# A change to a kernel

A Trainium2 kernel in raw Bass. Each change is traced through the code before it is run; then its result is given, and at the end why.

## The inputs

From the reference program:

~~~python
D_MODEL = 1024
BATCH = 1
SEQ = 256
DEPTH = 2
BLOCK = 128
EPS = 1e-6
NEG = -1e30
MLA_HEADS = 8
MLA_Q_RANK = 256
MLA_KV_RANK = 128
MLA_NOPE = 64
MLA_ROPE = 32
MLA_V = 64
MLA_WIDTH = MLA_HEADS * MLA_V
ROPE_THETA = 10000.0
SWA_HEADS = 8
SWA_KV_HEADS = 2
SWA_GROUP = SWA_HEADS // SWA_KV_HEADS
SWA_HEAD_DIM = 64
SWA_WINDOW = 128
SWA_WIDTH = SWA_HEADS * SWA_HEAD_DIM
SWA_KV_WIDTH = SWA_KV_HEADS * SWA_HEAD_DIM
DIFF_HEADS = 4
DIFF_HEAD_DIM = 64
DIFF_WIDTH = DIFF_HEADS * 2 * DIFF_HEAD_DIM
REL_BUCKETS = 32
REL_MAX_DIST = 128
REL_HEADS = SWA_HEADS + DIFF_HEADS
N_BRANCH = 3
IN_SPLITS = (MLA_Q_RANK, MLA_KV_RANK, MLA_ROPE, MLA_WIDTH,
             SWA_WIDTH, SWA_KV_WIDTH, SWA_KV_WIDTH, SWA_WIDTH,
             DIFF_WIDTH, DIFF_WIDTH, DIFF_WIDTH, DIFF_WIDTH,
             N_BRANCH * D_MODEL)
IN_COLS = sum(IN_SPLITS)
N_EVEN = (DEPTH + 1) // 2
N_ODD = DEPTH // 2
LRU_WIDTH = D_MODEL // 2
LRU_BLOCKS = 8
LRU_BLOCK = LRU_WIDTH // LRU_BLOCKS
TOP_K = 2
def setup_inputs(seed=0):
    out = dict(first_inputs(seed))
    for name, value in second_inputs(seed + 1).items():
        if name != "x":
            out[name + "_2"] = value
    return out
def setup_inputs(seed=0):
    import zlib
    import numpy as np
    out = dict(_drawn_inputs(seed))
    spreads = {}
    factors = {'g_q': 4.65,
     'sink': 8.0,
     'norm_mix_2': 2.936,
     'norm_ffn_2': 2.77,
     'norm_final_2': 8.11,
     'ev_ga_b_2': 8.0,
     'ev_gx_b_2': 8.0,
     'ev_f_b_2': 15.131,
     'od_gate_b_2': 5.156,
     'od_head_norm_2': 4.667}
    for name, (base, spread) in spreads.items():
        noise = np.random.default_rng([zlib.crc32(name.encode()), seed]).standard_normal(out[name].shape)
        drawn = base * np.exp(spread * noise) if base else spread * noise
        out[name] = __import__('jax').numpy.asarray(drawn.astype(out[name].dtype))
    for name, factor in factors.items():
        out[name] = (out[name] * factor).astype(out[name].dtype)
    return out
~~~

## The kernel

This version passes the check below. Parts that the changes do not touch are left out, as marked.

~~~python
from contextlib import ExitStack
import numpy as np
import concourse.bass as bass
from concourse import mybir
F32 = mybir.dt.float32
F32R = mybir.dt.float32r
I32 = mybir.dt.int32
U32 = mybir.dt.uint32
ALU = mybir.AluOpType
ACT = mybir.ActivationFunctionType
AX_X = mybir.AxisListType.X
P = 128
EPS = 1e-6
NEG = -1e30
HEAD = 64
ROPE = 32
# ... lines 17 to 47 left out
    before = (j < i)
# ... lines 49 to 56 left out
    def tick(self, sem, *step, by=1):
        self.counts[sem.name] = self.counts.get(sem.name, 0) + by
        self.counts[(sem.name, *step)] = self.counts[sem.name]
        return by
    def when(self, sem, *step):
        return self.known.get((sem.name, *step), 1)
def two_blocks(nc, A, C, out, known):
    _, S, D = A["x"].shape
    L = A["w_in"].shape[0]
    KD, NT = D // P, S // P
# ... lines 67 to 70 left out
    tick, when = ticks.tick, ticks.when
# ... lines 72 to 94 left out
    PIECE, PIECES = KD * P, 4
    with ExitStack() as over:
# ... lines 97 to 100 left out
        left_hi, left_lo = (sb("left_" + n, KD, S, dt=F32R, within=over) for n in ("hi", "lo"))
# ... lines 102 to 137 left out
    sq_flat = sb("sq", KD * S, within=dense)
    probs = split(sq_flat, 4, NT, S)
    sq = split(sq_flat, KD, S)
# ... lines 141 to 166 left out
    before, iota = mean[256], mean[128]
# ... lines 168 to 213 left out
    gq, gk, glog = place(4, S), place(4, S), place(4, S)
    gv = place(NT, 1024)
# ... lines 216 to 221 left out
    lr = place(S)
# ... lines 223 to 226 left out
    gz, go = place(8, S), place(8, S)
# ... lines 228 to 232 left out
    vec_at, rows = {}, []
# ... lines 234 to 245 left out
    def vec(name, i, n=1):
        a = vec_at[name] + i
        return vecs[:, a:a + n]
# ... lines 249 to 274 left out
    rtok = few(8)
# ... lines 276 to 285 left out
    psum_ready = sem("psum_ready")
    act_step, dve_step, ada_step = sem("act_step"), sem("dve_step"), sem("ada_step")
    weighted_step = sem("weighted_step")
    x_ready, h_ready, sq_ready, rstd_ready = sem("x_ready"), sem("h_ready"), sem("sq_ready"), sem("rstd_ready")
    upper_ready, lower_ready = sem("upper_ready"), sem("lower_ready")
    h_upper_ready, h_split = sem("h_upper_ready"), sem("h_split")
    left_hi_ready, left_ready = sem("left_hi_ready"), sem("left_ready")
    piece_hi_ready, piece_ready = sem("piece_hi_ready"), sem("piece_ready")
    lame_ready, root_ready = sem("lame_ready"), sem("root_ready")
    rstd_row = sem("rstd_row")
    vecs_ready, mod_ready, const_ready = sem("vecs_ready"), sem("mod_ready"), sem("const_ready")
    ada_ready, modsum_ready = sem("ada_ready"), sem("modsum_ready")
    scaled_rows = sem("scaled_rows")
    proj_ready, sum_turned, prob_scaled = sem("proj_ready"), sem("sum_turned"), sem("prob_scaled")
    tanh_ready, modrow_ready, c_in = sem("tanh_ready"), sem("modrow_ready"), sem("c_in")
    z_ready, cn_ready, rope_ready = sem("z_ready"), sem("cn_ready"), sem("rope_ready")
# ... lines 302 to 321 left out
    def item(key, src, shape=None, copies=None):
# ... lines 323 to 339 left out
    ADA_UNITS = [u for _, u in ADA_LATER.items()]
    ADA_SLOW = [u for _, u in ADA_SPREAD.items()]
# ... lines 342 to 349 left out
        if (key, l) in ADA_LATER:
# ... lines 351 to 359 left out
        for key, a, b in edges:
# ... lines 361 to 405 left out
    for n, key in enumerate(EVEN_IN):
# ... lines 407 to 417 left out
    for n, key in enumerate(ODD_IN):
# ... lines 419 to 429 left out
        for key in [(name, l) for name in names] + [("gcols", l, i) for i in range(12)] + \
# ... lines 431 to 435 left out
        key, j = uppers[n]
# ... lines 437 to 457 left out
        key, j = pieces[n]
# ... lines 459 to 463 left out
    def wrote(*key):
        tick(psum_ready, *key)
        return 1
    def psum(eng, *key):
        eng.wait_ge(psum_ready, when(psum_ready, *key))
        return bank[known.get(("bank", *key), 0)]
# ... lines 470 to 484 left out
    SCALE = {"a": float(HEAD + ROPE) ** -0.5, "b": HEAD ** -0.5, "c": HEAD ** -0.5, "f": HEAD ** -0.5}
# ... lines 486 to 562 left out
    def _(pe):
# ... lines 564 to 566 left out
        def claim(group, key, freed_by, *step):
            n = order[group][turn[group] % 4]
            turn[group] += 1
            if n in busy:
                pe.wait_ge(busy[n][0], busy[n][1])
            busy[n] = (freed_by, when(freed_by, *step))
            ticks.counts[("bank", *key)] = n
            return bank[n]
# ... lines 575 to 580 left out
        def chunk(key, group, freed_by, step, K, left, right, cols=S, rows=P, base=0, fresh=None):
            b = claim(group, key, freed_by, *step)
            for k in range(K):
                if fresh:
                    pe.wait_ge(h_ready, when(h_ready, *fresh, k))
                m = nc.tensor.matmul(b[base:base + rows, 0:cols], left(k), right(k), start=(k == 0), stop=(k == K - 1))
            m.then_inc(psum_ready, wrote(*key))
            return b
        def mean_square(key, n, scale, tile=sq, first=0, halfway=lambda: None):
# ... lines 590 to 601 left out
        def token_squares(key):
            b = claim("gemm", ("ms", *key), rstd_ready, *key)
            for k in range(KD):
                pe.wait_ge(sq_ready, when(sq_ready, *key, k))
                m = token_square(b, 0, sq, k, 1024, k == 0, k == KD - 1)
            m.then_inc(psum_ready, wrote("ms", *key))
        def spread(key, first, n, freed_by, *step, group="gemm"):
            pe.wait_ge(rstd_ready, when(rstd_ready, *key))
            b = claim(group, ("r", *key, first), freed_by, *step)
            for t in range(n):
                m = nc.tensor.matmul(b[:, P * t:P * t + P], rtok[:, first + t:first + t + 1].broadcast_to([P, P]), ident,
                                     start=True, stop=True)
            m.then_inc(psum_ready, wrote("r", *key, first))
        def keep_busy(n):
            b = order["attn"][turn["attn"] % 4]
            pe.wait_ge(*busy[b])
            for _ in range(n):
                nc.tensor.matmul(bank[b][:, 0:P], mean[1024], ident, start=True, stop=True)
        ms_bank = {}
        def mean_square_part(key, k, group):
            if k == 0:
                ms_bank[key] = claim(group, ("ms", *key), rstd_ready, *key)
            pe.wait_ge(sq_ready, when(sq_ready, *key, k))
            m = token_square(ms_bank[key], 0, sq, k, 1024, k == 0, k == KD - 1)
            if k == KD - 1:
                m.then_inc(psum_ready, wrote("ms", *key))
# ... lines 628 to 647 left out
                        upper_used[first[tile] + j] = ticks.counts["psum_ready"]
# ... lines 649 to 671 left out
        def project_piece(item_key, j, key, freed_by, fresh=None):
            w = take_piece(item_key, j, KD, P)
            b = claim("gemm", key, freed_by, *key)
            for k in range(KD):
                if fresh:
                    pe.wait_ge(left_ready, when(left_ready, *fresh, k))
                m = product(b[:, 0:S], [t[:, k] for t in w], (left_hi[:, k], left_lo[:, k]), k == 0, k == KD - 1)
            m.then_inc(psum_ready, wrote(*key))
            release_piece(item_key, j)
# ... lines 681 to 694 left out
        def modulation_rows(i):
            b = claim("attn", ("modrow", i), modrow_ready, i)
            for k in range(KD):
                if k % 4 == 0:
                    w = take("ada", 0, 2 * i + k // 4)
                group = slice(32 * (k % 4), 32 * (k % 4) + 32)
# ... lines 701 to 734 left out
        def scores(u):
# ... lines 736 to 738 left out
            pe.wait_ge(proj_ready, when(proj_ready, "kn", l, 3))
            pe.wait_ge(proj_ready, when(proj_ready, "krows", l))
# ... lines 741 to 744 left out
        def pair_scores(*pair):
            banks = [claim("attn", ("s", br, l, i), scored, br, l, i) for br, l, i, _ in pair]
            br, l = pair[0][0:2]
            pe.wait_ge(proj_ready, when(proj_ready, "kb" if br == "b" else "kc", l, 0 if br == "b" else 3))
# ... lines 749 to 765 left out
        def values(u):
# ... lines 767 to 769 left out
            pe.wait_ge(proj_ready, when(proj_ready, "vc", l, 1))
# ... lines 771 to 775 left out
        def pair_values(u, w):
# ... lines 777 to 779 left out
            pe.wait_ge(proj_ready, when(proj_ready, *(("va", l, 1) if br == "a" else ("vb", l))))
# ... lines 781 to 838 left out
        for l in range(L):
# ... lines 840 to 871 left out
            pe.wait_ge(proj_ready, when(proj_ready, "kr", l))
# ... lines 873 to 883 left out
            for m_ in range(2):
                pe.wait_ge(proj_ready, when(proj_ready, "qr", l, m_))
# ... lines 886 to 898 left out
            for name in ("zb", "qc", "kc", "vc", "zc"):
                for j in range(2):
# ... lines 901 to 906 left out
                    if name + "1" * j == "zb":
                        b = claim("gemm", ("vb", l), proj_ready, "vb", l)
                        pe.wait_ge(proj_ready, when(proj_ready, "vbt", l))
# ... lines 910 to 929 left out
            for i in range(4):
                pe.wait_ge(sq_ready, when(sq_ready, "sub", l, i, 0))
                m = token_square(b, 2 * i, subsq, i, 128, i == 0, True)
            m.then_inc(psum_ready, wrote("ms", "sub", l))
            for c in range(2, KD):
                branch_out("b", l, c)
                if c in (3, 4):
                    spread(("sub", l), 4 * (c - 3), 4, dve_step, "sub", l, 2 * (c - 3) + 1)
# ... lines 938 to 942 left out
            project(*rows_of[0:3], fresh=("y", l))
            for c in range(3, KD):
                project(rows_of[c])
                mean_square_part(("post", l), c - 3, "attn")
            for c in range(KD - 3, KD):
                mean_square_part(("post", l), c, "attn")
# ... lines 949 to 955 stand in the diff
                for b, (name, c, tile) in zip(banks, targets):
                    w = take_piece((tile,), c % 2, KD, P)
                    m = product(b[:, 0:S], [t[:, k] for t in w], (left_hi[:, k], left_lo[:, k]), k == 0, k == KD - 1)
# ... lines 959 to 965 stand in the diff
        for k in range(KD):
            if k == KD // 2:
                spread(("mix", 0), 0, NT, rstd_row, "mix", 0, group="attn")
            m = nc.tensor.matmul(b[:, 0:S], flogw[:, k], h[:, k], start=(k == 0), stop=(k == KD - 1))
        m.then_inc(psum_ready, wrote("flog"))
        def project_rows(name):
            for c in range(4):
                project_piece((name + "1" * (c // 2),), c % 2, (name, c), scaled_rows)
# ... lines 974 to 997 left out
        def fox_values(i):
# ... lines 999 to 1003 left out
            pe.wait_ge(proj_ready, when(proj_ready, "vf", i // 4))
# ... lines 1005 to 1022 left out
        pe.wait_ge(scaled_rows, when(scaled_rows, "kf", 3))
# ... lines 1024 to 1054 left out
        def up(i):
            for j in range(2):
                b = claim("gemm", ("up", i, j), hidden_ready, "scaled", i, j)
                for a, name in enumerate(("f1", "f3")):
                    w = take_piece((name, i), j, KD, P)
                    for k in range(KD):
                        if i == j == a == 0:
                            pe.wait_ge(left_ready, when(left_ready, "ffn", 0, k))
# ... lines 1063 to 1066 left out
                    if i == j == 0 and a == 0:
                        mean_square_part(("ffn", 0), KD - 1, "gemm")
                    elif i == j == 0:
                        spread(("ffn", 0), 0, NT, rstd_row, "ffn", 0)
        up(0)
        for i in range(NF):
            if i + 1 < NF:
                up(i + 1)
            for j in range(2):
                pe.wait_ge(hidden_ready, when(hidden_ready, "parts", i, j))
                down(i, j, i == NF - 1 and j == 1)
# ... lines 1078 to 1096 stand in the diff
                              lambda k: lr[0:16, :])
        for j in range(4):
            project_tokens_pieces(("gv" + str(j) * (j > 0),), ("gv", j), proj_ready)
        def turn_keys(p):
            pe.wait_ge(gla_dve, when(gla_dve, "kstate", 2 * p + 1))
            b = claim("gemm", ("kst", p), gla_act, "kst", p)
# ... lines 1103 to 1106 left out
        def chunk_scores(p):
            b = claim("gemm", ("gs", p), gscore_ready, p)
            for n in range(4):
                hd, tok = 2 * p + n // 2, slice(P * (n % 2), P * (n % 2) + P)
# ... lines 1111 to 1122 left out
        def head_outputs(hd):
            b = claim("attn", ("go", hd), gla_act, "o", hd)
            pe.wait_ge(gscore_ready, when(gscore_ready, hd // 2))
            for t in range(NT):
                for e in range(2):
                    at = S * e + P * t
                    nc.tensor.matmul(b[:, at:at + P], gv[:, t, S * hd + P * e:S * hd + P * e + P], gscore[:, hd, t],
                                     start=True, stop=False, skip_group_check=True)
                    for n in range(max(2 * t, 1), 2 * t + 2):
                        pe.wait_ge(gstate_ready, when(gstate_ready, hd // 2, n - 1))
                        tok = slice(S * e + 64 * n, S * e + 64 * n + 64)
                        m = nc.tensor.matmul(b[:, tok], gstate[:, n - 1, hd, P * e:P * e + P],
                                             qdec[:, hd, 64 * n:64 * n + 64], start=False, stop=True,
# ... lines 1136 to 1142 stand in the diff
        chunk_states(0)
        gate_piece(1)
        turn_keys(1)
        chunk_scores(1)
        head_outputs(0)
# ... lines 1148 to 1151 left out
        def head_squares(p):
            b = claim("gemm", ("ms", "gla", p), rstd_ready, "gla", p)
            for hd in (2 * p, 2 * p + 1):
                for e in range(2):
                    pe.wait_ge(sq_ready, when(sq_ready, "gla", hd, e))
# ... lines 1157 to 1170 left out
        def token_logits(c):
            if c == 0:
                logits.append(claim("attn", ("logitsT",), route_ready, "logits"))
            pe.wait_ge(weighted_step, when(weighted_step, "odout", c))
# ... lines 1175 to 1195 left out
        for g in range(2):
            pe.wait_ge(weighted_step, when(weighted_step, "odout", 4 * g + 3))
# ... lines 1198 to 1459 left out
    def _(act):
# ... lines 1461 to 1482 left out
        def squares(key, n, src, ready, behind=lambda k: None):
# ... lines 1484 to 1487 left out
        def two(s, *key):
            tick(s, *key[:-1], key[-1])
            tick(s, *key[:-1], key[-1] + 1)
            return 2
        def pair_squares(key, src, ready):
            for c in range(0, KD, 2):
                act.wait_ge(*ready(c + 1))
                nc.scalar.activation(sq[:, c:c + 2], src[:, c:c + 2], ACT.Square).then_inc(sq_ready, two(sq_ready, *key, c))
        def piece_upper(n):
            if n >= len(pieces):
                return
            i = where[pieces[n][0]]
            act.wait_ge(slot_loaded[i % RING], loaded_at[i])
            if n >= PIECES:
                act.wait_ge(psum_ready, piece_used[n - PIECES])
            src = piece_source(n)
            nc.scalar.activation(piece_tiles(n, *src.shape[1:])[0], src, ACT.Copy)\
                .then_inc(piece_hi_ready, tick(piece_hi_ready, n))
# ... lines 1506 to 1519 left out
        def row_root(*key, slot):
            b = psum(act, "r", *key, 0)
            nc.scalar.activation(rstd[:, slot], b[:, 0:S], ACT.Copy).then_inc(rstd_row, tick(rstd_row, *key))
        def pair_uppers(key):
            for c in range(0, KD, 2):
                act.wait_ge(h_ready, when(h_ready, *key, c + 1))
                nc.scalar.activation(left_hi[:, c:c + 2], h[:, c:c + 2], ACT.Copy)\
                    .then_inc(left_hi_ready, two(left_hi_ready, *key, c))
# ... lines 1528 to 1537 left out
        def copy_out(key, dst, n=S):
            b = psum(act, *key)
            nc.scalar.activation(dst, b[0:dst.shape[0], 0:n], ACT.Copy).then_inc(proj_ready, tick(proj_ready, *key))
        def half_tanh(key, dst):
            b = psum(act, *key)
            nc.scalar.activation(dst, b[:, 0:S], ACT.Tanh, scale=0.5).then_inc(tanh_ready, tick(tanh_ready, *key))
        def exps(u):
# ... lines 1545 to 1548 left out
            for t in range(NT):
                s = src[:, S * t:S * t + S] if br == "a" else sbias[:, n % 2, t]
                m = nc.scalar.activation(probs[:, n % 4, t], s, ACT.Exp, bias=nmx[:, n % 4, t:t + 1],
                                         scale=SCALE["a"] if br == "a" else 1.0, accum_out=den[:, n % 4, t:t + 1])
# ... lines 1553 to 1574 left out
        def squared_out(u):
            br, l, i, _ = u
            if br == "c":
                b = psum(act, "o", br, l, i)
                nc.scalar.activation(subsq[:, i // 2], b[:, 0:S], ACT.Square)\
                    .then_inc(sq_ready, tick(sq_ready, "sub", l, i // 2, 0))
                nc.scalar.activation(o["c"][:, i // 2], b[:, 0:S], ACT.Copy)\
                    .then_inc(oc_ready, tick(oc_ready, "sq", l, i // 2))
# ... lines 1583 to 1602 left out
        def upper_rows(br, l):
            act.wait_ge(o_ready, when(o_ready, "b", l, 7))
            nc.scalar.activation(o_parts(br)[0], o[br], ACT.Copy).then_inc(o_upper_ready, tick(o_upper_ready, br, l))
        for l in range(L):
# ... lines 1607 to 1611 left out
            else:
                token_root("pre", l)
                for k in range(KD):
                    act.wait_ge(h_ready, when(h_ready, "pre", l, k))
                    nc.scalar.activation(h_hi(k), h[:, k], ACT.Identity, bias=mod[:, k:k + 1])\
                        .then_inc(h_upper_ready, tick(h_upper_ready, "pre", l, k))
            if l == 0:
                def rows_upper(c):
                    act.wait_ge(h_ready, when(h_ready, "pre", l, c + 1))
                    nc.scalar.activation(h_hi(c, 2), h[:, c:c + 2], ACT.Copy)\
                        .then_inc(h_upper_ready, two(h_upper_ready, "pre", l, c))
# ... lines 1623 to 1637 left out
            for c, key in enumerate((("cq", l, 0), ("cq", l, 1), ("ckv", l, 0))):
                b = psum(act, *key)
                name = ("q", l, c) if c < 2 else ("kv", l, 0)
                nc.scalar.activation(sq[:, c], b[:, 0:S], ACT.Square).then_inc(sq_ready, tick(sq_ready, *name))
# ... lines 1642 to 1659 left out
            def reversed_rows(name, c, dst):
                b = psum(act, name, l, c)
                nc.scalar.activation(split(dst, NT, P), split(b[:, 0:S], NT, P)[:, :, ::-1], ACT.Copy)\
                    .then_inc(proj_ready, tick(proj_ready, name, l, c))
            for c in range(4):
                reversed_rows("qb", c, qb[:, c])
            def two_heads(name, c, dst):
                b = psum(act, name, l, c)
                nc.scalar.activation(dst(2 * c)[0:HEAD], b[0:HEAD, 0:S], ACT.Copy)
                nc.scalar.activation(dst(2 * c + 1)[0:HEAD], b[HEAD:P, 0:S], ACT.Copy)\
                    .then_inc(proj_ready, tick(proj_ready, name, l, c))
# ... lines 1671 to 1691 left out
            if l == 0:
                modulation(0, 4)
                act.wait_ge(lru_dve, when(lru_dve, "lam_abs"))
                nc.scalar.activation(lru_p, lru_p, ACT.Exp, scale=-1.0).then_inc(lru_act, tick(lru_act, "lam"))
# ... lines 1696 to 1706 left out
            for j in range(2):
                b = psum(act, "vc", l, j)
                nc.scalar.activation(vc[:, :, 256 * j:256 * j + 256], b.rearrange("p (t n) -> p t n", t=NT), ACT.Copy)\
                    .then_inc(proj_ready, tick(proj_ready, "vc", l, j))
# ... lines 1711 to 1713 left out
            every = krope[HEAD:HEAD + ROPE].unsqueeze(1).broadcast_to([ROPE, 4, S])
            nc.scalar.activation(kn[HEAD:HEAD + ROPE], every, ACT.Copy)
            nc.scalar.activation(gates[HEAD:HEAD + ROPE, 20:24], every, ACT.Copy)\
                .then_inc(proj_ready, tick(proj_ready, "krows", l))
# ... lines 1718 to 1728 left out
            for c in range(KD):
                act.wait_ge(y_ready, when(y_ready, "sum", l, c))
                nc.scalar.activation(h_hi(c), gates[:, c], ACT.Copy).then_inc(h_upper_ready, tick(h_upper_ready, "y", l, c))
            act.wait_ge(mod_ready, when(mod_ready, "gpost", l))
            for c in range(KD):
                b = psum(act, "out", l, c)
                nc.scalar.activation(sq[:, c], b[:, 0:S], ACT.Square, scale=0.5)\
                    .then_inc(sq_ready, tick(sq_ready, "post", l, c))
# ... lines 1737 to 1744 left out
        for c in range(0, KD, 2):
            act.wait_ge(x_ready, when(x_ready, "l", L - 1, c + 1))
            nc.scalar.activation(sq[:, c:c + 2], x[:, c:c + 2], ACT.Square).then_inc(sq_ready, two(sq_ready, "mix", 0, c))
            act.wait_ge(weighted_step, when(weighted_step, "l", L - 1, c + 1))
            nc.scalar.activation(left_hi[:, c:c + 2], h[:, c:c + 2], ACT.Copy)\
                .then_inc(left_hi_ready, two(left_hi_ready, "mix", 0, c))
# ... lines 1751 to 1753 left out
        act.wait_ge(psum_ready, when(psum_ready, "ms", "mix", 0))
# ... lines 1755 to 1765 left out
        def lru_gate(g, c):
            b = psum(act, "lru", g, c)
            nc.scalar.activation((rg, ig)[g][:, c], b[:, 0:S], ACT.Tanh, scale=0.5,
                                 bias=halfb[:, 4 * g + c:4 * g + c + 1]).then_inc(lru_act, tick(lru_act, "gate", g, c))
# ... lines 1770 to 1772 left out
        nc.scalar.activation(tmp[:, 0], tmp[:, 0], ACT.Exp, scale=-1.0).then_inc(lru_act, tick(lru_act, "fexp"))
# ... lines 1774 to 1786 left out
        nc.scalar.activation(ug, rg, ACT.Tanh).then_inc(lru_act, tick(lru_act, "tanh"))
# ... lines 1788 to 1793 left out
        nc.scalar.activation(ug, ug, ACT.Sqrt, scale=-1.0).then_inc(lru_act, tick(lru_act, "root"))
# ... lines 1795 to 1811 left out
        def fox_v(j):
            b = psum(act, "vf", j)
            for t in range(NT):
                m = nc.scalar.activation(vf[:, t, 256 * j:256 * j + 256], b[:, 256 * t:256 * t + 256], ACT.Copy,
                                         scale=rtok[:, t:t + 1])
            m.then_inc(proj_ready, tick(proj_ready, "vf", j))
# ... lines 1818 to 1834 left out
        def row_upper(k):
            left_upper(("ffn", 0), k, h[:, k], weighted_step, when(weighted_step, "evout", k), into=row_hi)
            piece_upper(EVOUT + k + PIECES)
        squares(("ffn", 0), KD, x, lambda k: (x_ready, when(x_ready, "evout", k)), behind=row_upper)
        token_root("ffn", 0)
        row_root("ffn", 0, slot=0)
        GQ0 = piece_no[("gq",), 0]
        for p in range(UP, GQ0):
            (name, *i), j = pieces[p]
            if name == "f3":
                n = 2 * i[0] + j
                act.wait_ge(hidden_ready, when(hidden_ready, "scaled", i[0], j))
                nc.scalar.activation(silu[:, n % 4], silu[:, n % 4], ACT.Silu).then_inc(silu_ready, tick(silu_ready, "ffn", n))
# ... lines 1848 to 1872 stand in the diff
            act.wait_ge(gla_dve, when(gla_dve, "b", hd))
            nc.scalar.activation(qdec[:, hd], glog[:, hd], ACT.Exp).then_inc(gla_act, tick(gla_act, "eb", hd))
            nc.scalar.activation(kintra[:, hd], glog[:, hd], ACT.Exp, scale=-1.0)\
                .then_inc(gla_act, tick(gla_act, "enb", hd))
            nc.scalar.activation(decay[:, hd], glog[:, hd, 63:256:64], ACT.Exp).then_inc(gla_act, tick(gla_act, "decay", hd))
            for n in range(CHUNKS):
                nc.scalar.activation(kstate[:, hd, 64 * n:64 * n + 64], glog[:, hd, 64 * n:64 * n + 64], ACT.Exp,
                                     scale=-1.0, bias=glog[:, hd, 64 * n + 63:64 * n + 64])\
                    .then_inc(gla_act, tick(gla_act, "es", hd))
        key_row("gq", 0)
        key_row("gq", 1)
        for c in range(4):
            b = psum(act, "glog", c)
            nc.scalar.activation(glog[:, c], b[:, 0:S], ACT.Identity, bias=vec("od_gate_b_2", c))\
                .then_inc(gla_act, tick(gla_act, "glog", c))
        act.wait_ge(gla_dve, when(gla_dve, "abs"))
        nc.scalar.activation(kintra, kintra, ACT.Exp, scale=-1.0).then_inc(gla_act, tick(gla_act, "exp"))
        key_row("gq", 2)
        act.wait_ge(gla_dve, when(gla_dve, "one"))
        nc.scalar.activation(kintra, kintra, ACT.Ln).then_inc(gla_act, tick(gla_act, "ln"))
        key_row("gq", 3)
        key_row("gk", 0)
        for hd in range(4):
            head_decays(hd)
            if hd < 3:
                key_row("gk", hd + 1)
        for j in range(4):
            values_out(j)
        def keys_out(p):
            b = psum(act, "kst", p)
# ... lines 1903 to 1909 stand in the diff
            m = nc.scalar.activation(sq[:, 2 * hd:2 * hd + 2].rearrange("p a b -> p (a b)"), b, ACT.Square)
            for e in range(2):
                by = tick(sq_ready, "gla", hd, e)
            m.then_inc(sq_ready, 2)
            nc.scalar.activation(go[:, 2 * hd:2 * hd + 2].rearrange("p a b -> p (a b)"), b, ACT.Copy)\
# ... lines 1915 to 1952 left out
        act.wait_ge(rstd_ready, when(rstd_ready, "ffn", 1))
# ... lines 1954 to 1975 left out
        def rows_out(i, n, packed):
            act.wait_ge(item_products, at(item_products, i, "gather", n))
            b = split(bank[GB[n]], 4, P)
            if packed:
                return nc.scalar.activation(xe_light[:, 4 * n:4 * n + 4], b[:, :, 0:ROOM], ACT.Copy)
            return nc.scalar.activation(xe_hi[:, 4 * n:4 * n + 4], b, ACT.Copy)
        def expert_item(i, packed=False, after_light=False):
            for q, (w, blk, half) in enumerate(halves):
# ... lines 1984 to 1988 left out
                for step, n in after(q):
# ... lines 1990 to 2003 left out
                    elif step == "xe" and packed:
                        if n == 1:
                            rows_out(i, n, packed).then_inc(item_scalar, sum(tick(item_scalar, "xe", g) for g in range(2)))
                    elif step == "xe":
                        rows_out(i, n, packed).then_inc(item_scalar, tick(item_scalar, "xe", n))
# ... lines 2009 to 2051 left out
        nc.scalar.activation(slot_gate, eps, ACT.Copy, scale=0.0).then_inc(own_scalar, tick(own_scalar, "none"))
# ... lines 2053 to 2062 left out
        nc.scalar.activation(y_rows[:, 0:512], bank[4], ACT.Copy, scale=slot_gate).then_inc(last_scalar, tick(last_scalar, "y"))
# ... lines 2064 to 2071 left out
    def _(dve):
        V = nc.vector
# ... lines 2074 to 2087 left out
        def modulation_step(l, i, k):
            first_tile, second_tile = (where["ada", l, 2 * i + a] for a in range(2))
            if k == 0:
                group = ADA_SLOW if (l, i) in ADA_SLOW else ADA_UNITS
                n = group.index((l, i)) - (1 if group is ADA_SLOW else 2)
                if n >= 0:
                    dve.wait_ge(psum_ready, when(psum_ready, "mod", *group[n]))
# ... lines 2095 to 2121 left out
        for t in range(NT):
            for g in range(2):
                b = psum(dve, "xT", t, g)
                V.tensor_copy(x[:, 4 * g:4 * g + 4, P * t:P * t + P], b.rearrange("p (c n) -> p c n", n=P))\
                    .then_inc(x_ready, tick(x_ready, "in", t, g))
# ... lines 2127 to 2152 left out
        def inverse_tokens(*key, first=0, n=NT):
            dve.wait_ge(root_ready, when(root_ready, *key))
            V.reciprocal(rtok[:, first:first + n], rtok[:, first:first + n]).then_inc(rstd_ready, tick(rstd_ready, *key))
# ... lines 2156 to 2159 left out
        def two(s, *key):
            tick(s, *key[:-1], key[-1])
            tick(s, *key[:-1], key[-1] + 1)
            return 2
        def gate(name, dst, *key):
            dve.wait_ge(tanh_ready, when(tanh_ready, name, *key))
            V.scalar_tensor_tensor(dst, dst, 1.0, bank_of(name, *key)[:, 0:S], ALU.add, ALU.mult)\
                .then_inc(z_ready, tick(z_ready, name, *key))
        def piece_lower(n):
            if n >= len(pieces):
                return
            dve.wait_ge(piece_hi_ready, when(piece_hi_ready, n))
            src = piece_source(n)
            hi, lo = piece_tiles(n, *src.shape[1:])
            V.tensor_tensor(lo, src, hi.bitcast(F32), ALU.subtract).then_inc(piece_ready, tick(piece_ready, n))
            freed_at[where[pieces[n][0]]] = (piece_ready, ticks.counts["piece_ready"])
        def left_lower(key, k, src, into=(left_hi, left_lo)):
            dve.wait_ge(left_hi_ready, when(left_hi_ready, *key, k))
            V.tensor_tensor(into[1][:, k], src, into[0][:, k].bitcast(F32), ALU.subtract)\
                .then_inc(left_ready, tick(left_ready, *key, k))
        def weighted(weight, c, *ready):
            dve.wait_ge(x_ready, when(x_ready, *ready, c))
            V.tensor_scalar(h[:, c], x[:, c], weight, None, ALU.mult)\
                .then_inc(weighted_step, tick(weighted_step, *ready, c))
# ... lines 2184 to 2191 left out
        def pair_lower(key, c):
            pair = slice(c, c + 2)
            dve.wait_ge(left_hi_ready, when(left_hi_ready, *key, c + 1))
            V.tensor_tensor(left_lo[:, pair], h[:, pair], left_hi[:, pair].bitcast(F32), ALU.subtract)\
                .then_inc(left_ready, two(left_ready, *key, c))
# ... lines 2197 to 2290 left out
        def split_h(name, l, c, n=2):
# ... lines 2292 to 2294 left out
            m.then_inc(h_split, two(h_split, name, l, c) if n > 1 else tick(h_split, name, l, c))
# ... lines 2296 to 2312 left out
        for l in range(L):
            if l == 0:
# ... lines 2315 to 2319 left out
                def half_gain(a):
                    quarter = slice(4 * a, 4 * a + 4)
                    parts = [split(t, 2, 8)[:, :, quarter] for t in (mod[:, 0:16], modsum[:, 0:16], vec("b_ada", 0, 16))]
# ... lines 2323 to 2326 left out
                for a in range(2):
                    half_gain(a)
                    for k in range(4 * a, 4 * a + 4):
                        V.tensor_scalar(h[:, k], h[:, k], gain[:, k:k + 1], mod[:, k:k + 1], ALU.mult, ALU.add)\
                            .then_inc(h_ready, tick(h_ready, "pre", l, k))
# ... lines 2332 to 2339 left out
            else:
                for k in range(KD):
                    dve.wait_ge(x_ready, when(x_ready, "l", l - 1, k))
                    V.tensor_scalar(h[:, k], x[:, k], gain[:, k:k + 1], None, ALU.mult)\
                        .then_inc(weighted_step, tick(weighted_step))
# ... lines 2345 to 2347 left out
                dve.wait_ge(weighted_step, ticks.counts["weighted_step"])
                for c in range(0, KD + 2, 2):
                    if c < KD:
                        V.tensor_tensor(h[:, c:c + 2], h[:, c:c + 2], twice(r), ALU.mult).then_inc(h_ready, two(h_ready, "pre", l, c))
# ... lines 2352 to 2366 left out
            dve.wait_ge(proj_ready, when(proj_ready, "ckv", l, 0))
# ... lines 2368 to 2433 left out
            def sub_norm(c):
                r = spread_root("sub", l, first=4 * (c // 2))[:, S * (c % 2):S * (c % 2) + S]
                dve.wait_ge(oc_ready, when(oc_ready, "sq", l, c))
# ... lines 2437 to 2477 left out
            for c in range(0, KD + 2, 2):
                if c < KD:
                    V.tensor_tensor(yo[:, c:c + 2], yo[:, c:c + 2], twice(r), ALU.mult).then_inc(dve_step, tick(dve_step, "yo", l, c))
                if c > 0:
                    pair = slice(c - 2, c)
                    dve.wait_ge(dve_step, when(dve_step, "yo", l, c - 2))
                    V.tensor_tensor(x[:, pair], x[:, pair], yo[:, pair], ALU.add).then_inc(x_ready, two(x_ready, "l", l, c - 2))
                if l == L - 1:
                    after_sum(c - 2)
        def normed(key, parts=False, behind=lambda: None):
            inverse_tokens(*key)
            behind()
            r = spread_root(*key)[:, 0:S]
            dve.wait_ge(weighted_step, ticks.counts["weighted_step"])
            for c in range(0, KD + 2, 2):
                if c < KD:
                    V.tensor_tensor(h[:, c:c + 2], h[:, c:c + 2], twice(r), ALU.mult).then_inc(h_ready, two(h_ready, *key, c))
                if parts and c > 0:
                    pair = slice(c - 2, c)
                    dve.wait_ge(left_hi_ready, when(left_hi_ready, *key, c - 1))
                    V.tensor_tensor(left_lo[:, pair], h[:, pair], left_hi[:, pair].bitcast(F32), ALU.subtract)\
                        .then_inc(left_ready, two(left_ready, *key, c - 2))
        def residual(*key, weights, behind=lambda c: None, last=lambda c: None):
            for c in range(KD):
                b = psum(dve, *key, c)
                V.tensor_tensor(x[:, c], b[:, 0:S], x[:, c], ALU.add).then_inc(x_ready, tick(x_ready, *key, c))
                behind(c)
                weighted(weights(c), c, *key)
                last(c)
        inverse_tokens("mix", 0)
        piece_lower(PIECES)
# ... lines 2509 to 2518 stand in the diff
        for c in range(4):
            rows_out("xr", c, (every, conv[:, c, 3:3 + S]))
        piece_lower(1 + PIECES)
        b = psum(dve, "flog")
        V.tensor_tensor(clog, b[:, 0:S], rstd[:, 0], ALU.mult).then_inc(clog_ready, tick(clog_ready, "flog_rows"))
# ... lines 2524 to 2527 left out
        def convolve(c):
            dve.wait_ge(scaled_rows, when(scaled_rows, "xr", c))
            link(V.tensor_scalar(xc[:, c], conv[:, c, 0:S], vec("ev_conv_w_2", c), vec("ev_conv_b_2", c), ALU.mult, ALU.add))
            for j in range(1, 4):
                m = V.scalar_tensor_tensor(xc[:, c], conv[:, c, j:j + S], vec("ev_conv_w_2", 4 * j + c), xc[:, c],
# ... lines 2533 to 2553 left out
        for c in range(4):
            dve.wait_ge(lru_act, when(lru_act, "gate", 0, c))
            m = V.tensor_scalar(rg[:, c], rg[:, c], 1.0, nsp[:, c:c + 1], ALU.add, ALU.mult)
        m.then_inc(lru_dve, tick(lru_dve, "loga"))
        dve.wait_ge(lru_act, when(lru_act, "gate", 1, 3))
# ... lines 2559 to 2613 left out
        def row_lower(c):
            dve.wait_ge(weighted_step, when(weighted_step, "evout", c))
# ... lines 2616 to 2624 left out
        dve.wait_ge(rstd_row, when(rstd_row, "ffn", 0))
        GQ0 = piece_no[("gq",), 0]
        for p in range(UP, GQ0):
            (name, *i), j = pieces[p]
            if name == "f3":
# ... lines 2630 to 2633 left out
                dve.wait_ge(silu_ready, when(silu_ready, "ffn", n))
                V.tensor_tensor(hidden[:, n % 4], silu[:, n % 4], hidden[:, n % 4], ALU.mult)\
                    .then_inc(hidden_ready, tick(hidden_ready, "ffn", i, j))
                dve.wait_ge(hidden_ready, when(hidden_ready, "ffn", i, j))
# ... lines 2638 to 2640 left out
                V.tensor_tensor(hidden_lo[:, n % 4], hidden[:, n % 4], hidden_hi[:, n % 4].bitcast(F32), ALU.subtract)\
                    .then_inc(hidden_ready, tick(hidden_ready, "parts", i, j))
            if p < GQ0 - 2:
                piece_lower(p + PIECES)
        for n in range(4):
            dve.wait_ge(psum_ready, when(psum_ready, "sums", n))
# ... lines 2647 to 2662 stand in the diff
        dve.wait_ge(gla_act, when(gla_act, "ln"))
        link(V.scalar_tensor_tensor(kstate, glog, 0.0, kintra, ALU.min, ALU.subtract))
        link(V.tensor_scalar(kstate, kstate, 1.0 / 16.0, None, ALU.mult))
        dve.wait_ge(loaded_gla, when(loaded_gla, "all"))
# ... lines 2667 to 2678 stand in the diff
            if hd < 3:
                piece_lower(GQ + 5 + hd + PIECES)
        for n in range(8):
            piece_lower(GV + n + PIECES)
        def mask_scores(p):
            b = psum(dve, "gs", p)
            V.tensor_tensor(gscore[:, 2 * p:2 * p + 2].rearrange("p a b c -> p (a b) c"),
                            b.rearrange("p (a c) -> p a c", a=4), chunkmask.unsqueeze(1).broadcast_to([P, 4, P]), ALU.mult)\
                .then_inc(gscore_ready, tick(gscore_ready, p))
        def carry_states(p):
            for n in range(CHUNKS - 1):
                b = psum(dve, "gst", p, n)
                if n == 0:
                    m = V.tensor_copy(gstate[:, 0, 2 * p:2 * p + 2].rearrange("p a b -> p (a b)"), b)
                else:
                    dve.wait_ge(gstate_ready, when(gstate_ready, p, n - 1))
                    for e in range(2):
                        hd = 2 * p + e
# ... lines 2697 to 2704 stand in the diff
            dve.wait_ge(gla_act, when(gla_act, "o", hd))
            for e in range(2):
                c = 2 * hd + e
                m = V.scalar_tensor_tensor(go[:, c], go[:, c], vec("od_head_norm_2", c), r, ALU.mult, ALU.mult)
            m.then_inc(dve_step, tick(dve_step, "gla", hd))
            dve.wait_ge(dve_step, when(dve_step, "gla", hd))
        def head_gate(hd):
            for c in (2 * hd, 2 * hd + 1):
                dve.wait_ge(z_ready, when(z_ready, "gg", c))
# ... lines 2714 to 2719 stand in the diff
        mask_scores(1)
        gated(2)
        carry_states(1)
        gated(3)
        inverse_tokens("gla", 0, n=4)
        for hd in range(2):
            head_norm(hd)
            head_gate(hd)
        gated(4)
        gated(5)
        inverse_tokens("gla", 1, first=4, n=4)
        gated(6)
        head_norm(2)
        head_gate(2)
        head_norm(3)
        gated(7)
        head_gate(3)
        V.memset(item_gate[:, :, NE:], 0.0)
        V.memset(item_pos[:, :, NE:], -1.0).then_inc(item_vector, tick(item_vector, by=max(span(item_vector), 1)))
        V.memset(room, float(P))
        V.memset(item_expert[:, NE:].bitcast(I32), 0).then_inc(route_ready, tick(route_ready, "cleared"))
        def expert_lower(i, q):
            dve.wait_ge(item_scalar, at(item_scalar, i, "hi", q))
            V.tensor_tensor(low_slot(q), ring_slot(q), w_hi[q % HIS].bitcast(F32), ALU.subtract)\
                .then_inc(item_vector, tick(item_vector, "lo", q))
        residual("odout", weights=lambda c: vec("norm_ffn_2", 8 + c))
        inverse_tokens("ffn", 1)
        b = psum(dve, "logitsT")
        dve.wait_ge(rstd_ready, when(rstd_ready, "ffn", 1))
        for t in range(NT):
            V.tensor_scalar(route[:, t, 0:8], b[:, 8 * t:8 * t + 8], rtok[:, t:t + 1], None, ALU.mult)\
                .then_inc(route_ready, tick(route_ready, "logits"))
        dve.wait_ge(route_ready, when(route_ready, "logits"))
        top, ids, mix = route[:, 2:4], route[:, 6:8], route[:, 8:10]
# ... lines 2754 to 2888 left out
            V.tensor_tensor(a, bank[(0, 1, 2, 5)[r]], a, ALU.add).then_inc(sem, tick(sem, "add", r))
# ... lines 2890 to 2994 left out
    def _(pool_engine):
# ... lines 2996 to 3022 left out
        pool_engine.wait_ge(psum_ready, when(psum_ready, "ms", "mix", 0))
# ... lines 3024 to 3132 left out
~~~

## The check

Each version is built for the chip and then run in the instruction-level simulator with its race detector on. The run must end, and the outputs must be finite and agree with the reference within bounds. A version can fail by a data race, a semaphore race, a deadlock, NaN or inf, wrong values, a read of memory that it has not written, or a refusal by the build. The simulator fills memory that was never written with NaN and refuses most reads of bytes that still belong to an earlier tile. The race detector takes semaphore waits and drains, with what follows from them, as order. Queue order serves between TensorE's matmuls and transposes, except in the row-tile case below; on another engine it does not order a compute instruction's write after an earlier compute instruction's read, whatever the distance. It also counts as data races, when nothing orders them, two engines on one PSUM bank and 32-partition quadrant, reads included; two matmuls from different row tiles of one tiling mode into one bank and quadrant; and two Pool instructions in which different Q7 cores both read or both write the same 16 partitions, the cores being counted from each operand's start partition. A wait on an engine's compute instruction covers its earlier compute instructions. Most reads of SBUF or PSUM bytes last written under another tensor's name are refused, padding included.

## Change 1, to the kernel above

~~~diff
--- before.py
+++ after.py
@@ -949,7 +949,7 @@
             keep_busy(4)
             spread(("post", l), 0, NT, dve_step, "yo", l, KD - 2)
             keep_busy(12)
-        def project_weighted(key, *targets):
+        def project_weighted(key, *targets, squares="attn"):
             banks = [claim("gemm", (name, c), scaled_rows, name, c) for name, c, _ in targets]
             for k in range(KD):
                 pe.wait_ge(left_ready, when(left_ready, *key, k))
@@ -959,7 +959,7 @@
                     if k == KD - 1:
                         m.then_inc(psum_ready, wrote(name, c))
                         release_piece((tile,), c % 2)
-                mean_square_part(key, k, "attn")
+                mean_square_part(key, k, squares)
         project_weighted(("mix", 0), *(("xr", c, "xr" + "1" * (c // 2)) for c in range(4)))
         pe.wait_ge(flog_spread, when(flog_spread, "all"))
         b = claim("attn", ("flog",), clog_ready, "flog_rows")
@@ -1078,19 +1078,21 @@
                 release_piece(("f2", i), j)
         for n in range(4):
             busy[4 + n] = (x_ready, when(x_ready, "ffn", 2 * n + 1))
-        token_squares(("mix", 1))
-        keep_busy(6)
-        spread(("mix", 1), 0, NT, h_ready, "mix", 1, KD - 1)
-        keep_busy(6)
+        project_weighted(("mix", 1), ("gq", 0, "gq"), ("gq", 1, "gq"), squares="gemm")
         w = take("lr")
-        chunk(("lr",), "gemm", proj_ready, ("lr",), KD, lambda k: w[:, k], lambda k: h[:, k], rows=16, fresh=("mix", 1))
+        b = claim("attn", ("lr",), scaled_rows, "lr")
+        for k in range(KD):
+            if k == KD // 2:
+                spread(("mix", 1), 0, NT, rstd_row, "mix", 1, group="attn")
+            m = nc.tensor.matmul(b[0:16, 0:S], w[:, k], h[:, k], start=(k == 0), stop=(k == KD - 1))
+        m.then_inc(psum_ready, wrote("lr"))
         release("lr")
         for name in ("gq", "gk"):
             for c in range(4):
-                project_piece((name + "1" * (c // 2),), c % 2, (name, c), proj_ready,
-                              fresh=("mix", 1) if (name, c) == ("gq", 0) else None)
-                if (name, c) == ("gq", 1):
-                    pe.wait_ge(proj_ready, when(proj_ready, "lr"))
+                if (name, c) not in (("gq", 0), ("gq", 1)):
+                    project_piece((name + "1" * (c // 2),), c % 2, (name, c), scaled_rows)
+                if (name, c) == ("gq", 2):
+                    pe.wait_ge(scaled_rows, when(scaled_rows, "lr"))
                     pe.wait_ge(loaded_gla, when(loaded_gla, "all"))
                     for d in range(4):
                         chunk(("glog", d), "gemm", gla_act, ("glog", d), 1, lambda k: w2lr[0:16, P * d:P * d + P],
@@ -1136,7 +1138,7 @@
                                              skip_group_check=True)
             m.then_inc(psum_ready, wrote("go", hd))
         def gate_piece(c):
-            project_piece(("gg" + ["", "1", "2", "3"][c // 2],), c % 2, ("gg", c), z_ready)
+            project_piece(("gg" + ["", "1", "2", "3"][c // 2],), c % 2, ("gg", c), scaled_rows)
         turn_keys(0)
         chunk_scores(0)
         gate_piece(0)
@@ -1848,25 +1850,30 @@
             if p < GQ0 - 2:
                 piece_upper(p + PIECES)
         root_table()
-        pair_squares(("mix", 1), x, lambda k: (x_ready, when(x_ready, "ffn", k)))
+        for c in range(0, KD, 2):
+            act.wait_ge(x_ready, when(x_ready, "ffn", c + 1))
+            nc.scalar.activation(sq[:, c:c + 2], x[:, c:c + 2], ACT.Square).then_inc(sq_ready, two(sq_ready, "mix", 1, c))
+            act.wait_ge(weighted_step, when(weighted_step, "ffn", c + 1))
+            nc.scalar.activation(left_hi[:, c:c + 2], h[:, c:c + 2], ACT.Copy)\
+                .then_inc(left_hi_ready, two(left_hi_ready, "mix", 1, c))
+        piece_upper(GQ0 - 2 + PIECES)
         token_root("mix", 1)
-        pair_uppers(("mix", 1))
-        for n in (GQ0 - 2, GQ0 - 1):
-            piece_upper(n + PIECES)
+        row_root("mix", 1, slot=0)
+        piece_upper(GQ0 - 1 + PIECES)
         act.wait_ge(psum_ready, when(psum_ready, "ms", "mix", 1))
         fetch(loaded_gla, chunkmask, C["chunkmask"])
         fetch(loaded_gla, restart, C["restart"])
         fetch(loaded_gla, w2lr[0:16, :], A["od_gate_w2_2"][0])
         ticks.counts[("loaded_gla", "all")] = ticks.counts["loaded_gla"]
         GQ, GV, GG = (piece_no[(key,), 0] for key in ("gq", "gv", "gg"))
-        copy_out(("lr",), lr[0:16, :])
         def key_row(name, c):
-            copy_out((name, c), (gq if name == "gq" else gk)[:, c])
             piece_upper(GQ + 4 * (name == "gk") + c + PIECES)
         def values_out(j):
             b = psum(act, "gv", j)
-            nc.scalar.activation(gv[:, :, 256 * j:256 * j + 256], b.rearrange("p (t n) -> p t n", t=NT), ACT.Copy)\
-                .then_inc(proj_ready, tick(proj_ready, "gv", j))
+            for t in range(NT):
+                m = nc.scalar.activation(gv[:, t, 256 * j:256 * j + 256], b[:, 256 * t:256 * t + 256], ACT.Copy,
+                                         scale=rtok[:, t:t + 1])
+            m.then_inc(proj_ready, tick(proj_ready, "gv", j))
             for n in range(2):
                 piece_upper(GV + 2 * j + n + PIECES)
         def head_decays(hd):
@@ -1903,7 +1910,8 @@
             nc.scalar.activation(kstate_t[:, 2 * p:2 * p + 2].rearrange("p a b c -> p (a b c)"), b, ACT.Copy)\
                 .then_inc(gla_act, tick(gla_act, "kst", p))
         def gate_out(c):
-            half_tanh(("gg", c), gz[:, c])
+            act.wait_ge(scaled_rows, when(scaled_rows, "gg", c))
+            nc.scalar.activation(gz[:, c], h[:, c], ACT.Tanh, scale=0.5).then_inc(tanh_ready, tick(tanh_ready, "gg", c))
             piece_upper(GG + c + PIECES)
         def head_out(hd):
             b = psum(act, "go", hd)
@@ -2509,10 +2517,11 @@
         link(V.memset(conv[:, :, 0:3], 0.0))
         dve.wait_ge(rstd_row, when(rstd_row, "mix", 0))
         def rows_out(name, c, *dsts):
-            b = psum(dve, name, c)
+            key = (name,) if c is None else (name, c)
+            b = psum(dve, *key)
             for rows, dst in dsts:
                 m = V.tensor_tensor(dst, b[rows, 0:S], rstd[rows, 0], ALU.mult)
-            m.then_inc(scaled_rows, tick(scaled_rows, name, c))
+            m.then_inc(scaled_rows, tick(scaled_rows, *key))
         def head_rows_out(name, c, dst):
             rows_out(name, c, *((slice(HEAD * e, HEAD * e + HEAD), dst[HEAD * e:HEAD * e + HEAD, e, c]) for e in range(2)))
         every = slice(0, P)
@@ -2647,16 +2656,25 @@
             pair = slice(2 * n, 2 * n + 2)
             V.tensor_tensor(x[:, pair].rearrange("p a b -> p (a b)"), bank[4 + n], x[:, pair].rearrange("p a b -> p (a b)"),
                             ALU.add).then_inc(x_ready, two(x_ready, "ffn", 2 * n))
-        for c in range(KD):
-            weighted(vec("norm_mix_2", 8 + c), c, "ffn")
-        normed(("mix", 1), parts=True)
-        for n in (GQ0 - 2, GQ0 - 1):
-            piece_lower(n + PIECES)
+        for c in range(0, KD + 2, 2):
+            if c < KD:
+                for k in (c, c + 1):
+                    weighted(vec("norm_mix_2", 8 + k), k, "ffn")
+            if c > 0:
+                pair_lower(("mix", 1), c - 2)
+        piece_lower(GQ0 - 2 + PIECES)
+        inverse_tokens("mix", 1)
+        dve.wait_ge(rstd_row, when(rstd_row, "mix", 1))
+        rows_out("gq", 0, (every, gq[:, 0]))
+        rows_out("gq", 1, (every, gq[:, 1]))
+        piece_lower(GQ0 - 1 + PIECES)
+        rows_out("lr", None, (slice(0, 16), lr[0:16, :]))
         GQ, GV, GG = (piece_no[(key,), 0] for key in ("gq", "gv", "gg"))
         piece_lower(GQ + PIECES)
         piece_lower(GQ + 1 + PIECES)
         dve.wait_ge(gla_act, when(gla_act, "glog", 3))
         V.scalar_tensor_tensor(kintra, glog, -1.0, glog, ALU.mult, ALU.max).then_inc(gla_dve, tick(gla_dve, "abs"))
+        rows_out("gq", 2, (every, gq[:, 2]))
         dve.wait_ge(gla_act, when(gla_act, "exp"))
         V.tensor_scalar(kintra, kintra, 1.0, None, ALU.add).then_inc(gla_dve, tick(gla_dve, "one"))
         piece_lower(GQ + 2 + PIECES)
@@ -2667,12 +2685,16 @@
         for hd in range(4):
             V.tensor_tensor_scan(glog[:, hd], restart, kstate[:, hd], 0.0, ALU.mult, ALU.add)\
                 .then_inc(gla_dve, tick(gla_dve, "b", hd))
+        rows_out("gq", 3, (every, gq[:, 3]))
         piece_lower(GQ + 3 + PIECES)
+        rows_out("gk", 0, (every, gk[:, 0]))
         piece_lower(GQ + 4 + PIECES)
         for hd in range(4):
             dve.wait_ge(gla_act, when(gla_act, "es", hd))
             V.scalar_tensor_tensor(qdec[:, hd], gq[:, hd], float(P) ** -0.5, qdec[:, hd], ALU.mult, ALU.mult)
-            dve.wait_ge(proj_ready, when(proj_ready, "gk", hd))
+            if hd > 0:
+                rows_out("gk", hd, (every, gk[:, hd]))
+            dve.wait_ge(scaled_rows, when(scaled_rows, "gk", hd))
             V.tensor_tensor(kintra[:, hd], gk[:, hd], kintra[:, hd], ALU.mult)
             V.tensor_tensor(kstate[:, hd], gk[:, hd], kstate[:, hd], ALU.mult)\
                 .then_inc(gla_dve, tick(gla_dve, "kstate", hd))
@@ -2697,8 +2719,14 @@
                         m = V.scalar_tensor_tensor(gstate[:, n, hd], gstate[:, n - 1, hd], decay[:, hd, n:n + 1],
                                                    b[:, S * e:S * e + S], ALU.mult, ALU.add)
                 m.then_inc(gstate_ready, tick(gstate_ready, p, n))
+        def gate_rows(c):
+            rows_out("gg", c, (every, h[:, c]))
         def gated(c):
-            gate("gg", gz[:, c], c)
+            if c < 7:
+                gate_rows(c + 1)
+            dve.wait_ge(tanh_ready, when(tanh_ready, "gg", c))
+            V.scalar_tensor_tensor(gz[:, c], gz[:, c], 1.0, h[:, c], ALU.add, ALU.mult)\
+                .then_inc(z_ready, tick(z_ready, "gg", c))
             piece_lower(GG + c + PIECES)
         def head_norm(hd):
             r = spread_root("gla", hd // 2, first=4 * (hd // 2))[:, S * (hd % 2):S * (hd % 2) + S]
@@ -2714,6 +2742,7 @@
                 V.scalar_tensor_tensor(go[:, c], go[:, c], 0.5, gz[:, c], ALU.mult, ALU.mult)\
                     .then_inc(go_ready, tick(go_ready, "y", c))
         mask_scores(0)
+        gate_rows(0)
         gated(0)
         carry_states(0)
         gated(1)
~~~

### Trace

1. The diff, hunk by hunk.
 - `project_weighted` gains `squares="attn"`; it selects the bank group of the "ms" claim.
 - PE, mix 1: `token_squares`, `spread` on gemm and `chunk(("lr",))` become `project_weighted` for gq 0 and gq 1 with `squares="gemm"`, then an lr claim and a spread on "attn". gq 2 onward and gk go through `project_piece(..., scaled_rows)`. The four glog chunks move from after gq 1 to after gq 2.
 - `gate_piece`: the bank is freed by `scaled_rows` instead of `z_ready`.
 - ACT: squares from `x` and `left_hi` from the weighted `h`; `row_root("mix", 1, slot=0)`; the copies of lr, gq and gk are gone; `values_out` scales by `rtok`.
 - ACT `gate_out`: tanh of `h[:, c]` in SBUF.
 - DVE `rows_out`: accepts `c is None`.
 - DVE, mix 1: `pair_lower`, `rows_out` of gq 0, gq 1 and lr, then of gq 2 after the glog wait.
 - DVE: `rows_out` of gq 3 and gk 0 to 3 among the scans and key products.
 - DVE: `gate_rows` writes `h[:, c]`; `gated` looks one chunk ahead.

2. `project_weighted` at mix 1. Its two targets claim gemm banks first, with `claim("gemm", (name, c), scaled_rows, name, c)`. At k = 0 `mean_square_part` claims a third, freed by `rstd_ready`. PE waits `left_ready` for each k and `sq_ready` for each k. DVE's weights come first, then `pair_lower(c - 2)`, which waits `left_hi_ready` for the pair. ACT squares a pair, waits `weighted_step`, and writes `left_hi`. Trip c=0 weights 0 and 1; c=2 weights 2 and 3 and lowers 0 and 1; c=8 lowers only 6 and 7. ACT never waits on `pair_lower` here, so this start-up chain moves.

3. Is `h` ready for the lr matmul, which has no wait of its own? The last `left_ready` wait covers DVE's subtraction, which waited for ACT's copy, which waited for `weighted_step`. All eight chunks of `h` are written by then.

4. lr and the spread. At k = 4 the spread waits `rstd_ready` for mix 1 on PE. DVE's `inverse_tokens("mix", 1)` stands after `pair_lower` and one `piece_lower`, and needs ACT's `token_root`, which needs the "ms" matmuls already issued. The r bank on attn is freed by `rstd_row` from `row_root`. ACT writes `rstd[:, 0]` only after the r bank is ready, hence after DVE's reciprocal and DVE's earlier reads of that slot. `rows_out` for gq 0 waits `rstd_row`. No cycle here. The attn banks' earlier DVE reads are covered by `busy[4 + n] = (x_ready, ...)`.

5. `rows_out("lr", None, (slice(0, 16), lr[0:16, :]))`: the key is `("lr",)`, matching `wrote("lr")` and the PE's `when(scaled_rows, "lr")`. Both inputs cover rows 0 to 15, one in PSUM and one in SBUF. The Trainium skill's PSUM page permits at most one PSUM tensor input for VectorE, and this has one.

6. gemm claims from mix 1 on. `claim` takes `order[group][turn[group] % 4]`, so the fourth later claim returns to the same bank. Call the position of gq 0 A:
 - gq 0 → A, freed by scaled_rows gq 0
 - gq 1 → B, freed by scaled_rows gq 1
 - ms mix 1 → C, freed by rstd_ready mix 1
 - lr and its spread claim attn, so gemm does not turn
 - gq 2 → D, freed by scaled_rows gq 2
 - glog 0 → A, glog 1 → B, glog 2 → C
 - glog 3 → D.

 Thus glog 3 executes `pe.wait_ge(busy[n][0], busy[n][1])` with the pair left by gq 2, namely `(scaled_rows, when(scaled_rows, "gq", 2))`.

7. Who meets that wait? Only DVE's `rows_out` ticks `scaled_rows`. The printed order in this phase is gq 0, gq 1, lr, then gq 2, so the value is reached only when `rows_out("gq", 2, ...)` runs. Just before it on DVE stand:
 - `dve.wait_ge(gla_act, when(gla_act, "glog", 3))`
 - the "abs" instruction
 - `rows_out("gq", 2, (every, gq[:, 2]))`.

 The wait therefore comes first.

8. Can `gla_act` reach "glog", 3 without glog 3's matmul? ACT runs `for c in range(4): b = psum(act, "glog", c)`, and each activation ticks `gla_act` once. For c = 3 it first waits `psum_ready` at the count of glog 3. That increment is on the glog 3 matmul, which follows the claim in `chunk`. So the cycle is:
 - PE, at the claim for glog 3, waits for scaled_rows gq 2
 - DVE, before `rows_out("gq", 2)`, waits for gla_act glog 3
 - ACT, at glog 3, waits for psum_ready glog 3
 - PE would give that after its claim.

 Each engine's wait stands before the instruction that would free the next one.

9. Could the ring differ, so that glog 3 lands on another bank? The modulus is printed as 4, and between gq 2 and glog 3 the only claims are glog 0, 1 and 2, since `pe.wait_ge` on scaled_rows and loaded_gla claims nothing. The entries of `order` are in a left-out line, but the same position recurs whatever bank it names. The earlier code has a similar return: ms, r, lr, gq 0, gq 1, then glog 0 to 3, with glog 3 on gq 1's bank. There gq 1 was freed by ACT's `key_row("gq", 1)`, which precedes the glog loop. The new code has no such early release for gq 2.

10. Does the glog wait before this also stick? `pe.wait_ge(scaled_rows, when(scaled_rows, "lr"))` is met by DVE's lr rows, which precede the wait on glog 3. glog 0, 1 and 2 run, their banks being freed by gq 0, gq 1 and the reciprocal. The stop is at glog 3 exactly.

11. Remaining places. `values_out` reads `rtok` after ACT itself waited for the r bank, so the reciprocal is done. `gate_rows` writes `h` after lr's rows waited on the matmul that read `h`; ACT's tanh is gated by `scaled_rows` and DVE's product by `tanh_ready`. `gated(3)` asks for gg 4 before `inverse_tokens("gla", 0)`; the PE order there is left out, so it is not judged. The algebra holds: projections of weighted x times the inverse root equal the former normalised projections.

12. Weighing. No race, bad operand or unwritten read was found on the way to glog 3. The circular wait among PE, DVE and ACT holds on every schedule, because each of the three waits is unconditional and in program order. The forecast is that the run stops with PE holding for gq 2's bank, DVE for glog 3 and ACT for glog 3's matmul.

Verdict before the run: it deadlocks (chance of passing: 3 in 100).

### Result

The version deadlocked.

~~~text
DeadlockException: Deadlock detected!
simulate(): machine quiescent with 18 timeline(s) still parked — deadlock:
  core 0 I-14484: parked on SemWait { wait: SyncWait { sync_type: semaphore, id: 118, ant_name: Some("psum_ready"), wait_mode: sem_ge_imm, wait_value: Some(503), wait_reg: None }, receive_overhead_ns: 8 }
  core 0 I-17781: parked on SemWait { wait: SyncWait { sync_type: semaphore, id: 173, ant_name: Some("gla_act"), wait_mode: sem_ge_imm, wait_value: Some(4), wait_reg: None }, receive_overhead_ns: 7 }
  core 0 I-19276: parked on SemWait { wait: SyncWait { sync_type: semaphore, id: 134, ant_name: Some("piece_ready"), wait_mode: sem_ge_imm, wait_value: Some(102), wait_reg: None }, receive_overhead_ns: 0 }
  core 0 I-19992: parked on SemWait { wait: SyncWait { sync_type: semaphore, id: 96, ant_name: Some("barrier_Pool_Activation_PE_DVE_SP_gather"), wait_mode: sem_ge_imm, wait_value: Some(4), wait_reg: None }, receive_overhead_ns: 8 }
[cut]
~~~

## Trying a fix

Steps 6 to 8 found it. The message shows a wait for gla_act at 4, DVE's wait for glog 3, and one for psum_ready at 503, likely ACT's; PE's own park is likely cut. gq 2's rows must precede DVE's glog wait.

~~~diff
--- before.py
+++ after.py
@@ -2673,7 +2673,7 @@
         piece_lower(GQ + PIECES)
         piece_lower(GQ + 1 + PIECES)
+        rows_out("gq", 2, (every, gq[:, 2]))
         dve.wait_ge(gla_act, when(gla_act, "glog", 3))
         V.scalar_tensor_tensor(kintra, glog, -1.0, glog, ALU.mult, ALU.max).then_inc(gla_dve, tick(gla_dve, "abs"))
-        rows_out("gq", 2, (every, gq[:, 2]))
         dve.wait_ge(gla_act, when(gla_act, "exp"))
         V.tensor_scalar(kintra, kintra, 1.0, None, ALU.add).then_inc(gla_dve, tick(gla_dve, "one"))
~~~

PE issues gq 2 after lr, with its piece already lowered by GQ0 - 2 + PIECES, so DVE can scale it and free the bank before glog 3. The order of scaled_rows increments is unchanged. gq 3 and gk 0 to 3 then return to banks freed in time. The remaining risk is the gate look-ahead: gated(3) asks for gg 4 before the reciprocal of gla 0, and the PE and ACT orders there are partly left out. Chance of passing: 77 in 100.

The patched version deadlocked.

~~~text
DeadlockException: Deadlock detected!
simulate(): machine quiescent with 9 timeline(s) still parked — deadlock:
  Core 0: DVE waits for PE, PE waits for DVE.
  The program has branches, so an instruction said to be still to come may never run.
  Core 0: DVE is stuck at I-17899 (TensorTensor, kernel.py:2523): psum_ready (Sem118) is 530 and must be >= 533. PE I-8540 (Matmult, kernel.py:612) would add 1, but comes 4 instructions after I-8536, where PE is stuck; 28 more instructions would add to it.
  Core 0: PE is stuck at I-8536 (EventSemaphore, just before kernel.py:612): rstd_ready (Sem126) is 13 and must be >= 14. DVE I-17905 (Reciprocal, kernel.py:2163) would add 1, but comes 3 instructions after I-17899, where DVE is stuck; 2 more instructions would add to it.
[cut]
~~~

### A second try, on top of the first

The first fault is gone and one that it hid now shows. DVE is stuck in `rows_out` for psum_ready 533, three instructions before the Reciprocal that gives rstd_ready 14. Those are the `gated` product, `piece_lower` and `inverse_tokens("gla", 0, n=4)`, so this is `gate_rows(4)` inside `gated(3)`. PE is stuck in `spread` for 14; its matmul gives 531, before gg 4. The look-ahead `if c < 7` set this off: DVE formerly read gg 4 only after the reciprocal and both head gates. A repair can keep the rows of gg 4 behind it. `gated(5)` asks for gg 6 before the second reciprocal, and `gated(6)` for gg 7 before head norms 2 and 3, the same slip. Placing those rows at their old reads mends all three; the other look-aheads stay.

~~~diff
--- before.py
+++ after.py
@@ -2723,5 +2723,5 @@
             rows_out("gg", c, (every, h[:, c]))
         def gated(c):
-            if c < 7:
+            if c in (0, 1, 2, 4):
                 gate_rows(c + 1)
             dve.wait_ge(tanh_ready, when(tanh_ready, "gg", c))
@@ -2755,11 +2755,14 @@
             head_norm(hd)
             head_gate(hd)
+        gate_rows(4)
         gated(4)
         gated(5)
         inverse_tokens("gla", 1, first=4, n=4)
+        gate_rows(6)
         gated(6)
         head_norm(2)
         head_gate(2)
         head_norm(3)
+        gate_rows(7)
         gated(7)
         head_gate(3)
~~~

DVE now gives rstd_ready 14 before it asks for gg 4, and gg 6 and 7 are asked for where the passing kernel read them. All eight rows are still produced once and in order, so the scaled_rows counts hold. The risk is ACT: its `gate_out(6)` now needs DVE's rows, and if it stands before the root of gla 1 in the left-out lines, a new cycle forms. The order on DVE makes that unlikely. Chance of passing: 80 in 100.

The patched version passed the check.

The run confirms that the two cycles are gone and no other stops the check; the patched version was not run on a chip. It cures both faults by moving DVE work and adds no wait. It gives up the look-ahead for gg 4, 6 and 7. Only gg 4 was shown to deadlock: calling gg 6 and 7 "the same slip" is a guess at PE's left-out order, and no run tested those moves alone.

## Why change 1 failed

The deciding rule comes from the code: `claim` takes a bank again only after its last reader's increment, so the freeing engine must not first wait for the later claim's result. Before the change ACT's `key_row("gq", 1)` freed glog 3's bank ahead of the glog loop.

The second fault follows a like rule for look-ahead: an engine must not ask early for a product that its producer issues after a matmul waiting for something which that same engine gives only after asking. PE issues the gla 0 `spread` before gg 4, and the spread needs DVE's reciprocal. Formerly `gated(4)` stood after `inverse_tokens("gla", 0, n=4)` and read gg 4 only there.

A chip would hang too: the Trainium skill's page on debugging hangs names unsatisfiable semaphore waits as a cause.

The trace in hindsight. The forecast was right, and steps 6 to 8 decided it. Step 9's contrast with the passing kernel also holds.

Step 7's claim that only `rows_out` ticks `scaled_rows` rests on the printed lines; parts of DVE and of the other engines are left out.

Step 11 asked the right question, whether `gated(3)` may want gg 4 before `inverse_tokens("gla", 0)`, and left it unjudged. The run after the first patch answered it: that order deadlocks as well. Step 12's weighing named one cycle where the change held two, the second hidden because the failing version stopped earlier.

To carry over. When bank release moves from one engine to another, or claims leave a four-bank ring, recount which claim gets each bank next. Then check that the engine freeing it does not first wait for the result of that later claim. When a consumer looks ahead, check also that the producer can reach that item without something the consumer gives only later.
